# A change to a kernel

A Trainium2 kernel in raw Bass. Each change is traced through the code before it is run; then its result is given, and at the end why.

## The inputs

From the reference program:

~~~python
D_MODEL = 1024
BATCH = 1
SEQ = 256
DEPTH = 2
RMS_EPS = 1e-6
GLA_HEADS = 4
GLA_KEY_DIM = 64
GLA_VALUE_DIM = 128
GLA_GATE_RANK = 16
GLA_GATE_NORMALIZER = 16.0
GLA_CHUNK = 64
LRU_WIDTH = 512
LRU_BLOCKS = 8
LRU_CONV_WIDTH = 4
LRU_C = 8.0
DIL_PATTERNS = ((128, 1), (512, 4), (2048, 16))
N_PATTERNS = 3
DIL_HEADS = 4
DIL_HEAD_DIM = 128
ATTN_BLOCK = 128
ROPE_THETA = 500000.0
ROPE_DIMS = DIL_HEAD_DIM // 4
N_BRANCHES = 3
BRANCH_WIDTH = 512
N_EXPERTS = 16
N_GROUPS = 4
EXPERTS_PER_GROUP = N_EXPERTS // N_GROUPS
TOPK_GROUPS = 1
TOP_K = 2
EXPERT_FF = 512
MOE_BLOCK = 256
IN_SPLITS = (GLA_HEADS * GLA_KEY_DIM, GLA_HEADS * GLA_KEY_DIM, GLA_HEADS * GLA_VALUE_DIM,
             GLA_HEADS * GLA_VALUE_DIM, GLA_GATE_RANK, LRU_WIDTH, LRU_WIDTH,
             3 * N_PATTERNS * DIL_HEADS * DIL_HEAD_DIM, N_BRANCHES * D_MODEL)
IN_COLS = sum(IN_SPLITS)
kernel_name = 'hybrid_gla_rglru_dilated_moe'
~~~

The reference program's inputs, by name, type and shape:

~~~text
x: float32 [1, 256, 1024]
positions: int32 [1, 256]
norm1_gain: float32 [2, 1024]
w_in: float32 [2, 1024, 10256]
gla_gate_up: float32 [2, 16, 256]
gla_gate_bias: float32 [2, 256]
gla_out_gain: float32 [2, 128]
lru_conv_w: float32 [2, 4, 512]
lru_conv_b: float32 [2, 512]
lru_w_a: float32 [2, 8, 64, 64]
lru_b_a: float32 [2, 512]
lru_w_x: float32 [2, 8, 64, 64]
lru_b_x: float32 [2, 512]
lru_lambda: float32 [2, 512]
q_norm_gain: float32 [2, 128]
k_norm_gain: float32 [2, 128]
w_branch: float32 [2, 3, 512, 1024]
w_out: float32 [2, 1024, 1024]
norm2_gain: float32 [2, 1024]
router_w: float32 [1024, 16]
router_b: float32 [16]
w_gate: float32 [2, 16, 1024, 512]
w_up: float32 [2, 16, 1024, 512]
w_down: float32 [2, 16, 512, 1024]
~~~

## The kernel

This version passes the check below. Parts that the changes do not touch are left out, as marked.

~~~python
from contextlib import ExitStack
import numpy as np
import concourse.bass as bass
from concourse import mybir
F32 = mybir.dt.float32
F32R = mybir.dt.float32r
I32 = mybir.dt.int32
ALU = mybir.AluOpType
ACT = mybir.ActivationFunctionType
AX = mybir.AxisListType
P = 128
D = 1024
T = 256
NT = T // P
DC = D // P
DEPTH = 2
# ... lines 17 to 20 left out
WC = W // P
# ... lines 22 to 27 left out
NE, NG, FF = 16, 4, 512
FC = FF // P
CAP = 64
PAIRS = NE // 2
NPASS = T // CAP
UNIT = 4096
BLK = 1024
RING = 9
MIX_RING = 3
BASE = 1
# ... lines 38 to 51 left out
                  ("in", C_G + 2048), ("in", C_G + 2560), ("branch", 2),
                  ("out", 0), ("out", 1)])
MIX_USES = [len(MIXER_UNITS[s::MIX_RING]) for s in range(MIX_RING)]
# ... lines 55 to 61 stand in the diff
             ("g", 1, 0), ("p", 1, 0), ("g", 1, 1), ("p", 1, 1),
             ("g", 2, 0), ("g", 2, 1), ("p", 2, 0), ("p", 2, 1))
# ... lines 64 to 67 left out
PIECES = 4
PIECE = UNIT // PIECES
PLAN = [(J_VA + k, k, n) for k in range(J_G - J_VA) for n in range(PIECES)]
# ... lines 71 to 79 left out
    return max(i for i, (j, _, _) in enumerate(PLAN) if j == job)
def unit_pieces(unit):
    return max(i for i, (_, k, _) in enumerate(PLAN) if k == unit) + 1
# ... lines 83 to 85 left out
    out, at = {}, 0
    for name, width in widths:
# ... lines 88 to 100 left out
def build(nc, x, positions, const, par, gain1, gain2, w_mix, w_gate, w_up, w_down, out):
    with ExitStack() as ctx:
        def sb(name, shape, dt=F32):
            return ctx.enter_context(nc.sbuf_tensor(name, shape, dt))
        class Signal:
            def __init__(self, name, per, base=0):
                self.sem = ctx.enter_context(nc.semaphore(name))
                self.per = per
                self.base = base
            def at(self, l, k):
                return l * self.per + k + self.base
        def sem(name):
            return ctx.enter_context(nc.semaphore(name))
        ring = sb("ring", [P, MIX_RING, UNIT])
        with nc.sbuf_tensor("w_hi", [P, PIECES, PIECE], F32R) as w_hi, \
                nc.sbuf_tensor("w_lo", [P, PIECES, PIECE], F32R) as w_lo:
            pass
        ring_down = sb("ring_down", [P, 2, UNIT])
        with nc.sbuf_tensor("br_hi", [P, 2, BLK], F32R) as br_hi, nc.sbuf_tensor("br_lo", [P, 2, BLK], F32R) as br_lo:
            pass
        ring_up = sb("ring_up", [P, UNIT])
        with nc.sbuf_tensor("below_selT", [P, 4 * BLK + 512], F32), nc.sbuf_tensor("selT", [P, 2, T], F32R) as selT, \
                nc.sbuf_tensor("below_ys", [P, BLK], F32), nc.sbuf_tensor("ys_hi", [P, D], F32R) as ys_hi, \
                nc.sbuf_tensor("ys_lo", [P, D], F32R) as ys_lo, nc.sbuf_tensor("below_sel", [P, 6 * BLK], F32), \
                nc.sbuf_tensor("sel", [P, NT, 4 * CAP], F32R) as sel:
            pass
        arena = sb("arena", [P, 16 * BLK])
        with nc.sbuf_tensor("hn_hi", [P, NT, D], F32R) as hn_hi:
# ... lines 129 to 131 left out
        with nc.sbuf_tensor("hT_hi", [P, DC, T], F32R) as hT_hi, nc.sbuf_tensor("hT_lo", [P, DC, T], F32R) as hT_lo:
            pass
        ring_odd = sb("ring_odd", [P, UNIT])
        xs = sb("xs", [P, NT, D])
# ... lines 136 to 145 left out
        small = sb("small", [P, 96])
# ... lines 147 to 149 left out
        slotp = [ctx.enter_context(nc.psum_tensor(f"slot{i}", [P, 1024], F32)) for i in range(2)]
        M0 = ctx.enter_context(nc.psum_tensor("M0", [P, 1024], F32))
        M1 = ctx.enter_context(nc.psum_tensor("M1", [P, 1024], F32))
# ... lines 153 to 158 left out
        def blk(i, n=1, off=0, width=None):
            a = i * BLK + off
            return arena[:, a:a + (width or n * BLK)]
# ... lines 162 to 164 left out
        eps, one = c("eps"), c("one")
# ... lines 166 to 196 left out
        hTs = blk(4, width=FC * P)
        rank2 = blk(5, off=736, width=NE * NT).rearrange("p (e t) -> p e t", e=NE)
        gw2 = blk(5, off=768, width=NE * NT).rearrange("p (e t) -> p e t", e=NE)
        gslot = blk(5, off=800, width=2)
        def rt(i, n=NT * NE):
            return blk(5, off=32 * i, width=n)
        ss, sd, rinv = small[:, 0:2], small[:, 2:4], small[:, 4:6]
        etot = small[:, 6:14]
        asum, arinv = small[:, 14:22], small[:, 30:38]
        grinv = small[:, 85:93]
# ... lines 207 to 212 stand in the diff
        cmp4 = small[0:1, 70:74]
        mxc = small[0:1, 74:75]
        loaded = [sem(f"loaded{s}") for s in range(RING)]
        mix_loaded = [sem(f"mix_loaded{s}") for s in range(MIX_RING)]
        consts_in, more_consts_in, pos_in, x_out = sem("consts_in"), sem("more_consts_in"), sem("pos_in"), sem("x_out")
        x_in = [sem(f"x_in{t}") for t in range(NT)]
        quarter = [sem(f"quarter{n}") for n in range(PIECES)]
        gain1_in = sem("gain1_in")
        par_in, gain2_in = sem("par_in"), sem("gain2_in")
# ... lines 222 to 228 stand in the diff
        mg_hi_ready, mg_lo_ready = Signal("mg_hi_ready", 2), Signal("mg_lo_ready", 2)
        hT_hi_ready = Signal("hT_hi_ready", 2 * NT)
# ... lines 231 to 236 stand in the diff
        rw_ready, parts_ps, parts_sb = Signal("rw_ready", 1), Signal("parts_ps", NT), Signal("parts_sb", NT)
        zero_one_ready, group_known = sem("zero_one_ready"), Signal("group_known", 1)
        low_ps, low_sb, z_ps = Signal("low_ps", 1), Signal("low_sb", 1), Signal("z_ps", 1)
        z_abs, decay_exp, decay_ln = Signal("z_abs", 1), Signal("decay_exp", 1), Signal("decay_ln", 1)
        cum_ready, exps_ready, gqk_ready = Signal("cum_ready", 1), Signal("exps_ready", 1), Signal("gqk_ready", 1)
# ... lines 242 to 257 left out
        logit_ps, rt_max, rt_exp = Signal("logit_ps", 1), Signal("rt_max", 1), Signal("rt_exp", 1)
        member_ready, rank_ps, count_ps = (Signal(n, 1) for n in ("member_ready", "rank_ps", "count_ps"))
        chosen_sum = Signal("chosen_sum", 1)
        hn_hi_ready, hn_lo_ready = Signal("hn_hi_ready", NT), Signal("hn_lo_ready", NT + 1)
        sel_ready, sel_hot, xg_ps, xg_sb = sem("sel_ready"), sem("sel_hot"), sem("xg_ps"), sem("xg_sb")
# ... lines 263 to 276 stand in the diff
            return 6 * it + 4 + USED_BASE
        def pair_done(it):
            return 6 * it + 6 + USED_BASE
# ... lines 280 to 290 left out
        def source(i):
            _, k, n = PLAN[i]
            if MIXER_UNITS[k][0] == "branch":
                view = ring[:, k % MIX_RING, :].rearrange("p (c n) -> p c n", c=WC)
                half, n = n // 2, n % 2
                return view[:, 2 * n:2 * n + 2, half * 512:(half + 1) * 512]
            view = in_layout(i, ring[:, k % MIX_RING, :])
            if len(view.shape) == 2:
                return view[:, n * PIECE:(n + 1) * PIECE]
            width = view.shape[2] // PIECES
            return view[:, :, n * width:(n + 1) * width]
        def piece_of(parts, i):
            return in_layout(i, parts[:, i % PIECES, :])
        @block.sync
        def _(sp):
            x_tiles = x.rearrange("b (t p) d -> p (b t) d", p=P)
            sp.dma_start(cst[:, 0:NFIRST], const[:, 0:NFIRST]).then_inc(consts_in, 16)
            for t in range(NT):
                sp.dma_start(xs[:, t, :], x_tiles[:, t, :]).then_inc(x_in[t], 16)
# ... lines 310 to 323 left out
            sp.dma_start(cst[:, NFIRST:], const[:, NFIRST:]).then_inc(more_consts_in, 16)
            mixer_unit(0, 2)
# ... lines 326 to 332 stand in the diff
                def couple(slot, pair, stage, half):
                    src = (w_gate, w_up, w_down)[stage][l:l + 1, bass.ds(pair, 1), half:half + 1]
# ... lines 335 to 368 left out
                for q in range(RING, COUPLES):
                    sp.wait_ge(half_used, 6 * start + q - RING + 1 + USED_BASE)
# ... lines 371 to 376 left out
                end = sp.value_load(pairs_end[0:1, 0:1], min_val=PAIRS * (l + 1), max_val=DEPTH * NPASS * PAIRS)
                with sp.If(end > start + PAIRS):
                    with sp.Fori(start + PAIRS, end, 2) as it:
                        for c in range(12):
                            sp.wait_ge(half_used, 6 * it + max(c - RING + 1, 0) + USED_BASE)
                            settle(sp)
                            couple(c % RING, it // 2 % (PAIRS // 2) * 2 + c // 6, c % 6 // 2, c % 2)
                start = end
                if l + 1 < DEPTH:
                    for k, slot in ((0, RING0), (2, RING2), (1, RING1)):
                        sp.wait_ge(half_used, 6 * end - 12 + (slot + 1 if slot >= 3 else slot + RING + 1) + USED_BASE)
                        settle(sp)
# ... lines 389 to 399 stand in the diff
        @block.tensor
        def _(pe):
# ... lines 402 to 407 stand in the diff
            pe.wait_ge(consts_in, 16)
            def keep_busy(n):
                for _ in range(n):
                    mm(M0[:, 768:768 + P], ident, ident, start=True, stop=True)
            start = 0
            for l in range(DEPTH):
                def taken_wait(j):
                    pe.wait_ge(taken[j % 2].sem, taken[j % 2].at(l, j // 2 + 1))
# ... lines 416 to 424 stand in the diff
                        last.then_inc((norm1_half, job_done)[half].sem, 1)
                def first_values():
                    o = slotp[J_VA % 2]
                    for half in range(2):
                        for t in range(NT):
# ... lines 430 to 440 stand in the diff
                                                  w[:, n, cc * 512:(cc + 1) * 512], start=n == cc == k == 0,
                                                  stop=n == PIECES - 1 and cc == 1 and k == 2)
# ... lines 443 to 451 left out
                def router_parts(t):
                    for half in range(2):
# ... lines 454 to 457 left out
                        for cc in range(4 * half, 4 * half + 4):
                            g = cc % 4 * LOW
                            last = mm(M0[g:g + LOW, t * 512:t * 512 + P], rwg[:, cc, :], hT[:, cc, t * P:(t + 1) * P],
                                      start=half == 0, stop=half == 1, skip_group_check=True)
                    last.then_inc(parts_ps.sem, 1)
                def stay_busy(n):
# ... lines 464 to 470 stand in the diff
                    ends = i == last_piece(PLAN[i][0])
                    last.then_inc(job_done.sem if ends else piece_used.sem, 1)
                def channel_major(j, h_hi, h_lo, middle=None):
                    pieces = [i for i in range(len(PLAN)) if PLAN[i][0] == j]
# ... lines 475 to 477 left out
                    for n, i in enumerate(pieces):
                        parts = parts_of(i, h_hi, h_lo)
# ... lines 480 to 487 left out
                            middle()
                def time_major(j, h_hi=hT_hi, h_lo=hT_lo, between=None):
# ... lines 490 to 496 stand in the diff
                                for k, (w, h) in enumerate(((hi, h_hi), (hi, h_lo), (lo, h_hi))):
                                    last = mm(o[:, t * 512:(t + 1) * 512], h[:, 2 * n + cc, t * P:(t + 1) * P],
# ... lines 499 to 503 left out
                if l == 0:
                    keep_busy(6)
# ... lines 506 to 518 stand in the diff
                pe.wait_ge(par_in, 16 * l + 16)
                if l == 0:
                    pe.wait_ge(more_consts_in, 16)
# ... lines 522 to 538 left out
                def lru_gates(name, dst):
                    wv = q(name).rearrange("p (c n) -> p c n", c=WC)
# ... lines 541 to 552 left out
                for hh in range(2):
                    for g in range(2):
                        for t in range(NT):
                            cols = slice(g * T + t * P, g * T + (t + 1) * P)
# ... lines 557 to 695 left out
                for cc in range(WC):
                    parts = parts_of(piece0 + cc, hT_hi, hT_lo)
# ... lines 698 to 728 left out
                mm(M1[:, NE:2 * NE], ones_r[:, :], member[:, 0:NE], start=False, stop=True,
                   skip_group_check=True).then_inc(rank_ps.sem, 1)
                mm(M1[:, 512:512 + NE], ones_r[:, :], member[:, 0:NE], start=True, stop=False, skip_group_check=True)
                mm(M1[:, 512:512 + NE], ones_r[:, :], member[:, NE:2 * NE], start=False, stop=True,
                   skip_group_check=True).then_inc(count_ps.sem, 1)
                stay_busy(3)
                G0, G1 = slotp
                def gather(quad, r, first=False):
# ... lines 737 to 739 left out
                    for c2 in range(2):
                        cc = 2 * r + c2
                        o = G0[:, bank * 512 + c2 * 256:bank * 512 + (c2 + 1) * 256]
                        for t in range(NT):
                            for k, part in enumerate((hn_hi, hn_lo)):
                                if first and r in (0, 2) and c2 == 0 and t == k == 1:
                                    pe.wait_ge(hn_lo_ready.sem, hn_lo_ready.at(l, NT + r // 2))
                                last = mm(o, part[:, t, cc * P:(cc + 1) * P], sel[:, t, :],
                                          start=t == k == 0, stop=t == NT - 1 and k == 1)
# ... lines 749 to 755 stand in the diff
                    for half in range(2):
                        for k, part in enumerate((ys_hi, ys_lo)):
# ... lines 758 to 763 stand in the diff
                    gather(start // 2, r, first=True)
                def weights(c, q, it, late):
                    slot = c % RING if late else q % RING
                    pe.wait_ge(loaded[slot], couple_loaded_late(l, it, c) if late else couple_loaded(l, start, q))
                    return slot_mem(slot).rearrange("p (e n) -> p e n", e=2)
                def pair(it, odd, n=None, first=False):
                    late = n is None
                    it0 = it - odd if late else None
                    for stage in range(2):
# ... lines 773 to 778 stand in the diff
                                for i in range(2):
                                    at = (2 * odd + i) * CAP
                                    last = mm(M0[i * CAP:(i + 1) * CAP, stage * FF:(stage + 1) * FF],
                                              xgT[:, cc, at:at + CAP], wv[:, i, cc % 4 * FF:(cc % 4 + 1) * FF],
# ... lines 783 to 799 left out
                    if not first:
                        mix(it, 1 - odd, it // 2 + odd, 1)
                        if not odd:
# ... lines 803 to 822 stand in the diff
                        for r in range(4):
                            gather((start + n) // 2, r)
                    pair(start + n, n % 2, n, first=n == 0)
                    if n == PAIRS - 4:
                        pe.wait_ge(pairs_known, l + 1)
                        settle(pe)
                        end = pe.value_load(pairs_end[0:1, 0:1], min_val=PAIRS * (l + 1), max_val=DEPTH * NPASS * PAIRS)
                with pe.Fori(start + PAIRS - 2, end, 2) as it:
                    pe.wait_ge(sel_hot, it // 2 + 1 + l)
                    for r in range(4):
# ... lines 833 to 840 stand in the diff
            A = nc.scalar.activation
            act.dma_start(pos_i[:, :], positions.rearrange("b (t p) -> p (b t)", p=P),
# ... lines 843 to 845 left out
            for l in range(DEPTH):
                high_parts = [0]
                def split_ahead(j, n):
                    for i in range(high_parts[0], min(last_piece(j) + n + 1, len(PLAN))):
                        _, k, _ = PLAN[i]
                        slot = k % MIX_RING
                        if k == 0:
                            act.wait_ge(quarter[i], 16 * (l + 1))
                        elif all(PLAN[b][1] != k for b in range(i)):
                            act.wait_ge(mix_loaded[slot], arrivals(slot, l, k // MIX_RING + 1))
                        if i >= PIECES:
                            before = i - PIECES
                            if before == last_piece(PLAN[before][0]):
                                act.wait_ge(job_done.sem, job_done.at(l, PLAN[before][0] + 1))
                            else:
                                act.wait_ge(piece_used.sem, piece_used.at(l, pieces_used(before)))
                        A(piece_of(w_hi, i), source(i), ACT.Copy).then_inc(hi_ready.sem, 1)
                        high_parts[0] = i + 1
                def done(j):
                    split_ahead(j, PIECES - 1)
                    act.wait_ge(job_done.sem, job_done.at(l, j + 1))
                    return slotp[j % 2]
                def warm_sqrt():
# ... lines 869 to 887 stand in the diff
                        act.wait_ge(ready.sem, ready.at(l, (t if half == 0 else J_NORM1 + t) + 1))
# ... lines 889 to 895 stand in the diff
                A(spz, spz, ACT.Exp, scale=-1.0).then_inc(lam_exp.sem, 1)
                o = done(J_VA)
                A(va, o[:, :], ACT.Copy).then_inc(taken[J_VA % 2].sem, 1)
                act.wait_ge(low_ps.sem, low_ps.at(l, 1))
                A(h0(0, T), M0[:, 512:512 + T], ACT.Copy).then_inc(low_sb.sem, 1)
# ... lines 901 to 903 left out
                A(qk_ch[:, 512:1024], o[:, 512:1024], ACT.Copy).then_inc(taken[J_QK % 2].sem, 1)
                split_ahead(J_QK, PIECES - 2)
                act.wait_ge(z_abs.sem, z_abs.at(l, 1))
                A(cum, cum, ACT.Exp, scale=-1.0).then_inc(decay_exp.sem, 1)
                act.wait_ge(decay_exp.sem, decay_exp.at(l, 1))
                A(cum, cum, ACT.Ln, bias=one).then_inc(decay_ln.sem, 1)
# ... lines 910 to 915 left out
                A(k_dec, la, ACT.Exp, scale=-1.0 / 16).then_inc(exps_ready.sem, 1)
# ... lines 917 to 926 left out
                for cc in range(WC):
                    w = A(gate_r[:, cc * T:(cc + 1) * T], M1[:, cc * T:(cc + 1) * T], ACT.Sigmoid,
                          bias=q("b_a")[:, cc:cc + 1])
# ... lines 930 to 932 left out
                for cc in range(WC):
                    w = A(gate_i[:, cc * T:(cc + 1) * T], M0[:, cc * T:(cc + 1) * T], ACT.Sigmoid,
                          bias=q("b_x")[:, cc:cc + 1])
# ... lines 936 to 938 left out
                for cc in range(WC):
                    A(tanh_y[:, cc * T:(cc + 1) * T], gate_r[:, cc * T:(cc + 1) * T], ACT.Tanh,
                      scale=sp_pos[:, cc:cc + 1])
                split_ahead(J_OG, 3)
                for cc in range(WC):
                    w = A(gate_r[:, cc * T:(cc + 1) * T], gate_r[:, cc * T:(cc + 1) * T], ACT.Exp,
                          scale=sp_neg[:, cc:cc + 1])
# ... lines 946 to 956 left out
                A(tanh_y, tanh_y, ACT.Sqrt).then_inc(lru_sqrt.sem, 1)
                def take_qk(u):
# ... lines 959 to 962 left out
                    A(qk_raw[u], o[:, :], ACT.Copy).then_inc(taken[j % 2].sem, 1)
                    split_ahead(j, PIECES)
                def qk_stats(u):
# ... lines 966 to 976 left out
                    A(asd[u % 2], asum, ACT.Sqrt, bias=eps, scale=1.0 / DH).then_inc(att_sd.sem, 1)
# ... lines 978 to 980 left out
                A(kdT, M0[:, 0:512], ACT.Copy).then_inc(kdT_sb.sem, 1)
# ... lines 982 to 986 left out
                A(gsq, M1[:, :], ACT.Square).then_inc(go_sq.sem, 1)
                take_qk(3)
                act.wait_ge(gmean_ps.sem, gmean_ps.at(l, 1))
                A(grinv, M0[:, 0:NT * HG], ACT.Sqrt, bias=eps).then_inc(grms.sem, 1)
                qk_stats(3)
                def branch_high(n):
# ... lines 993 to 996 left out
                    A(br_hi[:, n % 2, :], br[n], ACT.Copy).then_inc(br_hi_ready.sem, 1)
                for u in range(6):
# ... lines 999 to 1002 left out
                    elif j < J_G:
# ... lines 1004 to 1006 left out
                        A(v_att[u - 2], o[:, :], ACT.Copy).then_inc(taken[j % 2].sem, 1)
                        split_ahead(j, PIECES)
                    for n in ((), (0, 1), (2,), (3,), (4,), (5,))[u]:
                        act.wait_ge(attT_ps.sem, attT_ps.at(l, n + 1))
                        A(qk_raw[n], (M0, M1)[n % 2][:, :], ACT.Copy).then_inc(attT_sb.sem, 1)
# ... lines 1012 to 1018 left out
                for i in range(len(GATE_JOBS)):
# ... lines 1020 to 1034 left out
                    if 0 <= s < STEPS:
# ... lines 1036 to 1039 left out
                        A(probT[:, 0:wide], M1[:, 0:wide], ACT.Copy).then_inc(probT_sb.sem, 1)
# ... lines 1041 to 1054 left out
                    if s < STEPS:
# ... lines 1056 to 1059 left out
                        A(prob[:, 0:wide], sc[:, 0:wide], ACT.Exp, bias=anegm, scale=ASCALE,
                          accum_out=aden).then_inc(sc_exp.sem, 1)
# ... lines 1062 to 1064 left out
                def high_part(t):
                    act.wait_ge(rinv_ready.sem, rinv_ready.at(l, t + 1))
                    A(hn_hi[:, t, :], xs[:, t, :], ACT.Copy, scale=rinv[:, t:t + 1]).then_inc(hn_hi_ready.sem, 1)
# ... lines 1068 to 1079 left out
                A(small[:, 84:85], eps, ACT.Exp)
                act.wait_ge(rt_max.sem, rt_max.at(l, 1))
                A(rt(2), rt(1), ACT.Exp).then_inc(rt_exp.sem, 1)
                A(small[:, 93:94], eps, ACT.Silu)
# ... lines 1084 to 1109 stand in the diff
            setup = [0]
            def first(ins):
# ... lines 1112 to 1125 left out
            for bits in (8, 8, 8, 24):
                scale = 2.0 ** (bits - 1 - np.floor(np.log2(abs(rest))))
                part = np.rint(rest * scale) / scale
# ... lines 1129 to 1135 left out
            v.tensor_scalar(cosb[:, :, :], cosb[:, :, :], float(np.pi / 2), None, ALU.add).then_inc(setup_act, 1)
            start = 0
            for l in range(DEPTH):
# ... lines 1139 to 1148 left out
                def inverse_rms(n, t):
                    dve.wait_ge(rms_sd.sem, rms_sd.at(l, NT * n + t + 1))
                    link(v.reciprocal(rinv[:, t:t + 1], sd[:, t:t + 1]))
# ... lines 1152 to 1167 stand in the diff
                                           in1=gain_b[:, cols], op0=ALU.mult, op1=ALU.mult).then_inc(xn_ready.sem, 1)
                def first_hT_low(t, half):
                    dve.wait_ge(hT_hi_ready.sem, hT_hi_ready.at(l, 2 * t + half + 1))
                    part = hT_hi[:, 4 * half:4 * half + 4, t * P:(t + 1) * P]
                    v.tensor_tensor(hT_lo[:, 4 * half:4 * half + 4, t * P:(t + 1) * P],
                                    slotp[t][:, half * 512:(half + 1) * 512].rearrange("p (c t) -> p c t", c=4), part,
                                    ALU.subtract).then_inc((hT_lo_half.sem, taken[t].sem)[half], 1)
# ... lines 1175 to 1177 left out
                normed(0, 1)
                inverse_rms(0, 1)
# ... lines 1180 to 1191 stand in the diff
                                       op1=ALU.max).then_inc(lam_abs.sem, 1)
                split_ahead(J_VA, 0)
                dve.wait_ge(lam_exp.sem, lam_exp.at(l, 1))
                link(v.tensor_scalar(sps, spz, 2.0, None, ALU.add))
# ... lines 1196 to 1265 left out
                def qk_norm(u):
# ... lines 1267 to 1287 left out
                    v.tensor_tensor(x2, tmp[2], tmp[3], ALU.add).then_inc(att_in.sem, 1)
# ... lines 1289 to 1338 left out
                def merged_low(half):
                    dve.wait_ge(mg_hi_ready.sem, mg_hi_ready.at(l, half + 1))
                    rows = slice(half * WC, (half + 1) * WC)
                    v.tensor_tensor(hT_lo[:, rows, :],
                                    (M0, M1)[half][:, :].rearrange("p (c t) -> p c t", c=WC),
                                    hT_hi[:, rows, :], ALU.subtract).then_inc(mg_lo_ready.sem, 1)
                for i in range(len(GATE_JOBS)):
# ... lines 1346 to 1365 left out
                    if kind == "p":
# ... lines 1367 to 1372 left out
                        else:
# ... lines 1374 to 1377 left out
                            v.tensor_tensor(mg, mg, by_tile, ALU.add).then_inc(merged_ready.sem, 1)
# ... lines 1379 to 1390 left out
                    v.tensor_copy(before_r[:, :], c("before")).then_inc(zero_one_ready, 1)
                    v.tensor_copy(ones_r[:, :], ones).then_inc(zero_one_ready, 1)
                def add_out(t):
                    j = J_OUT + t
                    o = done(j)
                    v.tensor_tensor(xs[:, t, :], xs[:, t, :], o[:, :], ALU.add).then_inc(taken[j % 2].sem, 1)
                def inverse(t):
                    dve.wait_ge(rms_sd.sem, rms_sd.at(l, NT + t + 1))
                    v.reciprocal(rinv[:, t:t + 1], sd[:, t:t + 1]).then_inc(rinv_ready.sem, 1)
# ... lines 1400 to 1408 left out
                v.scalar_tensor_tensor(out=hn_lo[:, 0, :], in0=xs[:, 0, :], scalar=rinv[:, 0:1], in1=hn_hi[:, 0, :],
                                       op0=ALU.mult, op1=ALU.subtract).then_inc(hn_lo_ready.sem, 1)
# ... lines 1411 to 1414 left out
                def router_part(t):
                    dve.wait_ge(parts_ps.sem, parts_ps.at(l, t + 1))
                    v.tensor_copy(lparts[t], M0[:, t * 512:t * 512 + P]).then_inc(parts_sb.sem, 1)
# ... lines 1418 to 1439 left out
                v.tensor_tensor(e16(1), e16(1), per_tile(red[0]), ALU.subtract).then_inc(rt_max.sem, 1)
# ... lines 1441 to 1481 left out
                v.tensor_reduce(red[5], e16(3), AX.X, ALU.add).then_inc(chosen_sum.sem, 1)
# ... lines 1483 to 1487 left out
                def choose(e, base):
                    v.tensor_tensor(hot, c("iota")[:, bass.ds(base, CAP)].unsqueeze(1).unsqueeze(1)
                                    .broadcast_to((P, NT, 4, CAP)),
                                    rank2[:, bass.ds(e, 4), :].rearrange("p e t -> p t e").unsqueeze(3)
                                    .broadcast_to((P, NT, 4, CAP)), ALU.is_equal).then_inc(sel_hot, 1)
                def weigh(it, e):
                    dve.wait_ge(sel_hot, it // 2 + 1 + l)
                    v.tensor_tensor(selw.rearrange("p t (e s) -> p t e s", e=4), hot,
                                    gw2[:, bass.ds(e, 4), :].rearrange("p e t -> p t e").unsqueeze(3)
                                    .broadcast_to((P, NT, 4, CAP)), ALU.mult).then_inc(sel_ready, 1)
# ... lines 1498 to 1531 left out
                end = dve.value_load(pairs_end[0:1, 0:1], min_val=PAIRS * (l + 1), max_val=DEPTH * NPASS * PAIRS)
                def add_mix(n, t):
                    dve.wait_ge(mix_ps, NT * n + t)
                    v.tensor_tensor(xs[:, t, :], xs[:, t, :], (slotp[1], M1)[t][:, :], ALU.add)\
                        .then_inc(x_add[t], 1)
                def pair(it, odd, n=None, first=False):
                    dve.wait_ge(silu_ready, it + 1)
                    dve.wait_ge(half_used, up_done(it))
                    v.tensor_tensor(hs, silu_g, M0[:, FF:2 * FF], ALU.mult).then_inc(h_ready, 1)
                    if not first:
                        for t in range(NT):
                            add_mix(it, t)
                    if not odd:
                        dve.wait_ge(selT_ps, it // 2 + 1)
                        wT = slotp[0][:, 512:1024].rearrange("p (i t) -> p i t", i=2)
                        v.tensor_scalar(selT[:, :, :], wT, 0.0, None, ALU.is_gt)
# ... lines 1548 to 1559 stand in the diff
                            take_gather((start + n) // 2, r)
                    pair(start + n, n % 2, n, first=n == 0)
                with dve.Fori(start + PAIRS - 2, end, 2) as it:
                    for r in range(4):
# ... lines 1564 to 1573 stand in the diff
    k = np.zeros((P, NCONST), np.float32)
    def put(name, value):
        a, b = CONST[name]
# ... lines 1577 to 1601 left out
def parameters(a):
    k = np.zeros((DEPTH, P, NPAR), np.float32)
    for l in range(DEPTH):
# ... lines 1605 to 1607 left out
        def cols(v):
# ... lines 1609 to 1636 left out
        for u, (kind, at) in enumerate(MIXER_UNITS):
# ... lines 1638 to 1641 left out
def kernel(**inputs):
# ... lines 1643 to 1652 left out
    for name in ("w_gate", "w_up", "w_down"):
        rows = a[name].shape[2] // P
        halves = a[name].reshape(DEPTH, PAIRS, 2, 2, rows // 2, P, -1).transpose(0, 1, 3, 5, 2, 4, 6)
# ... lines 1656 to 1663 left out
~~~

## The check

Each version is built for the chip and then run in the instruction-level simulator with its race detector on. The run must end, and the outputs must be finite and agree with the reference within bounds. A version can fail by a data race, a semaphore race, a deadlock, NaN or inf, wrong values, a read of memory that it has not written, or a refusal by the build. The simulator fills memory that was never written with NaN and refuses most reads of bytes that still belong to an earlier tile.

## Change 1, to the kernel above

~~~diff
--- before.py
+++ after.py
@@ -55,7 +55,7 @@
 MIX_USES[0] -= 1
 STAGES = 3
 COUPLES = 2 * STAGES * PAIRS
-USED_BASE, LOADED_BASE = 12, 32
+USED_BASE, LOADED_BASE, Y_BASE = 12, 32, 3
 RING0, RING1, RING2 = 5, 2, 4
 J_NORM1, J_VA, J_QK, J_XB, J_YB, J_OG, J_Q, J_K, J_V, J_G = 0, 2, 3, 4, 5, 6, 7, 10, 13, 16
 GATE_JOBS = (("g", 0, 0), ("p", 0, 0), ("g", 0, 1), ("p", 0, 1),
@@ -207,6 +207,7 @@
         asd = (small[:, 22:30], small[:, 76:84])
         amax, anegm, aden, arden = (small[:, 38 + i:39 + i] for i in range(4))
         posf = small[:, 42:44]
+        ss_left = small[:, 94:96]
         spz, sps, sp2, spp, sp_neg, sp_pos = (small[:, 44 + 4 * i:48 + 4 * i] for i in range(6))
         total_pairs = small[0:1, 68:69]
         npass = small[0:1, 69:70]
@@ -222,7 +223,8 @@
         setup_step, setup_act, rope_ready = sem("setup_step"), sem("setup_act"), sem("rope_ready")
         pairs_known = sem("pairs_known")
         job_done = Signal("job_done", JOBS)
-        hi_ready, lo_ready = Signal("hi_ready", len(PLAN)), Signal("lo_ready", len(PLAN))
+        hi_ready, lo_ready = Signal("hi_ready", len(PLAN)), Signal("lo_ready", len(PLAN) - 1)
+        first_lo = Signal("first_lo", 1)
         piece_used = Signal("piece_used", pieces_used(len(PLAN) - 1))
         br_hi_ready, br_lo_ready = Signal("br_hi_ready", 3), Signal("br_lo_ready", 3)
         mgT_ps = Signal("mgT_ps", 2)
@@ -231,6 +233,7 @@
         norm1_half, hT_lo_half = Signal("norm1_half", NT), Signal("hT_lo_half", NT)
         taken = [Signal(f"taken{i}", JOBS // 2, BASE) for i in range(2)]
         dve_step = Signal("dve_step", 85)
+        rms_part = sem("rms_part")
         rms_sq, rms_sd = Signal("rms_sq", 2 * NT), Signal("rms_sd", 2 * NT)
         xn_ready, rinv_ready = Signal("xn_ready", 2 * NT), Signal("rinv_ready", NT)
         tr_half, hT_half = Signal("tr_half", NT), Signal("hT_half", NT)
@@ -263,14 +266,22 @@
         half_used, silu_ready, h_ready = sem("half_used"), sem("silu_ready"), sem("h_ready")
         hT_ps, hT_sb, selT_ps, selT_sb = sem("hT_ps"), sem("hT_sb"), sem("selT_ps"), sem("selT_sb")
         y_half, y_hi_ready, y_lo_ready = sem("y_half"), sem("y_hi_ready"), sem("y_lo_ready")
-        mix_ps = sem("mix_ps")
+        mix_ps, mix_early = sem("mix_ps"), Signal("mix_early", NT)
+        x_half = [sem(f"x_half{t}") for t in range(NT)]
         x_add = [sem(f"x_add{t}") for t in range(NT)]
         block = ctx.enter_context(nc.Block())
         settled = sem("settled")
         def settle(eng):
             eng.sem_inc(settled, 1)
+        def wait_low(eng, l, i):
+            ready, n = (first_lo, 1) if i == 0 else (lo_ready, i)
+            eng.wait_ge(ready.sem, ready.at(l, n))
         def arrivals(slot, l, k):
             return 16 * (l * MIX_USES[slot] + k - (slot == 0))
+        def y_parts(odd, late):
+            if late and odd:
+                return ((0, 512, slotp[1][:, 0:512]), (512, 768, slotp[1][:, 512:768]), (768, D, M0[:, 0:256]))
+            return ((0, 512, slotp[1][:, 0:512]), (512, D, slotp[1][:, 512:D]))
         def gate_done(it):
             return 6 * it + 2 + USED_BASE
         def up_done(it):
@@ -326,7 +337,9 @@
             start = 0
             for l in range(DEPTH):
                 def unit_used(k):
-                    sp.wait_ge(lo_ready.sem, lo_ready.at(l, unit_pieces(k)))
+                    if k == 0:
+                        wait_low(sp, l, 0)
+                    wait_low(sp, l, unit_pieces(k) - 1)
                 sp.wait_ge(x_add[NT - 1], start + BASE)
                 settle(sp)
                 sp.dma_start(g2[:, :], gain2[l]).then_inc(gain2_in, 16)
@@ -389,11 +402,17 @@
                         mixer_unit(l + 1, k)
                         if k == 0:
                             sp.dma_start(prm[:, :], par[l + 1]).then_inc(par_in, 16)
-            for t in range(NT):
-                sp.wait_ge(x_add[t], start + BASE)
-                settle(sp)
-                sp.dma_start(out.rearrange("b (t p) d -> p (b t) d", p=P)[:, t, :], xs[:, t, :]).then_inc(x_out, 16)
-            sp.wait_ge(x_out, 16 * NT)
+            out_tiles = out.rearrange("b (t p) d -> p (b t) d", p=P)
+            for half in range(2):
+                for t in range(NT):
+                    if half == 0:
+                        sp.wait_ge(x_half[t], DEPTH)
+                    else:
+                        sp.wait_ge(x_add[t], start + BASE)
+                    settle(sp)
+                    cols = slice(half * 512, (half + 1) * 512)
+                    sp.dma_start(out_tiles[:, t, cols], xs[:, t, cols]).then_inc(x_out, 16)
+            sp.wait_ge(x_out, 16 * 2 * NT)
             sp.wait_ge(par_in, 16 * DEPTH)
             sp.wait_ge(gain1_in, 16 * DEPTH)
             sp.wait_ge(gain2_in, 16 * DEPTH)
@@ -402,6 +421,7 @@
             mm = nc.tensor.matmul
             for s in (taken[0].sem, taken[1].sem, *x_add, mix_ps):
                 pe.sem_inc(s, BASE)
+            pe.sem_inc(y_lo_ready, Y_BASE)
             pe.sem_inc(half_used, USED_BASE)
             for s in loaded[0:3]:
                 pe.sem_inc(s, LOADED_BASE)
@@ -416,9 +436,9 @@
                 def open_slot(j):
                     pe.wait_ge(taken[j % 2].sem, taken[j % 2].at(l, j // 2))
                     return slotp[j % 2]
-                def norm1_transposes(t):
+                def norm1_transposes(t, halves=(0, 1)):
                     o = open_slot(J_NORM1 + t)
-                    for half in range(2):
+                    for half in halves:
                         pe.wait_ge(xn_ready.sem, xn_ready.at(l, 2 * t + half + 1))
                         for cc in range(4 * half, 4 * half + 4):
                             last = nc.tensor.transpose(o[:, cc * P:(cc + 1) * P], xn[:, t, cc * P:(cc + 1) * P], ident)
@@ -430,11 +450,12 @@
                             if half == 0:
                                 pe.wait_ge(hT_lo_half.sem, hT_lo_half.at(l, t + 1))
                                 if t == 1:
+                                    norm1_transposes(1, (1,))
                                     taken_wait(J_NORM1)
                             else:
                                 taken_wait(J_NORM1 + t)
                             for n in range(2 * half, 2 * half + 2):
-                                pe.wait_ge(lo_ready.sem, lo_ready.at(l, n + 1))
+                                wait_low(pe, l, n)
                                 for cc in range(2):
                                     for k, (w, h) in enumerate(((w_hi, hT_hi), (w_hi, hT_lo), (w_lo, hT_hi))):
                                         last = mm(o[:, t * 512:(t + 1) * 512], h[:, 2 * n + cc, t * P:(t + 1) * P],
@@ -464,7 +485,7 @@
                     for _ in range(n):
                         mm(slotp[1][:, 0:P], ident, ident, start=True, stop=True)
                 def parts_of(i, h_hi, h_lo):
-                    pe.wait_ge(lo_ready.sem, lo_ready.at(l, i + 1))
+                    wait_low(pe, l, i)
                     hi, lo = piece_of(w_hi, i), piece_of(w_lo, i)
                     return (hi, h_hi), (hi, h_lo), (lo, h_hi)
                 def piece_done(i, last):
@@ -490,7 +511,7 @@
                     pieces = [i for i in range(len(PLAN)) if PLAN[i][0] == j]
                     o = open_slot(j)
                     for n, i in enumerate(pieces):
-                        pe.wait_ge(lo_ready.sem, lo_ready.at(l, i + 1))
+                        wait_low(pe, l, i)
                         hi, lo = w_hi[:, i % PIECES, :], w_lo[:, i % PIECES, :]
                         for t in range(NT):
                             for cc in range(2):
@@ -506,13 +527,13 @@
                     pe.wait_ge(x_in[0], 16)
                     keep_busy(2)
                 else:
-                    keep_busy(3)
+                    keep_busy(6)
                 pe.wait_ge(rms_sd.sem, rms_sd.at(l, 1))
                 keep_busy(3)
                 norm1_transposes(0)
                 pe.wait_ge(rms_sd.sem, rms_sd.at(l, NT))
                 keep_busy(1)
-                norm1_transposes(1)
+                norm1_transposes(1, (0,))
                 pe.wait_ge(hT_hi_ready.sem, hT_hi_ready.at(l, 1))
                 keep_busy(2)
                 first_values()
@@ -749,7 +770,7 @@
                     last.then_inc(xg_ps, 1)
                 def mix(n, odd, quads, t):
                     if t == 0:
-                        pe.wait_ge(y_lo_ready, 2 * n)
+                        pe.wait_ge(y_lo_ready, 3 * n + Y_BASE)
                         pe.wait_ge(selT_sb, quads)
                     pe.wait_ge(x_add[1], n)
                     o = (G1, M1)[t]
@@ -758,6 +779,19 @@
                             last = mm(o[:, half * 512:(half + 1) * 512], selT[:, odd, t * P:(t + 1) * P],
                                       part[:, half * 512:(half + 1) * 512], start=k == 0, stop=k == 1)
                     last.then_inc(mix_ps, 1)
+                def last_mix(n, quads):
+                    pe.wait_ge(selT_sb, quads)
+                    pe.wait_ge(x_add[1], n)
+                    for i, (a, b) in enumerate(((0, 512), (512, 768), (768, 1024))):
+                        pe.wait_ge(y_lo_ready, 3 * n - 2 + i + Y_BASE)
+                        for t in range(NT):
+                            for k, part in enumerate((ys_hi, ys_lo)):
+                                last = mm((G1, M1)[t][:, a:b], selT[:, 1, t * P:(t + 1) * P], part[:, a:b],
+                                          start=k == 0, stop=k == 1, skip_group_check=True)
+                            if i == 0:
+                                last.then_inc(mix_early.sem, 1)
+                            elif i == 2:
+                                last.then_inc(mix_ps, 1)
                 pe.wait_ge(hn_lo_ready.sem, hn_lo_ready.at(l, 1))
                 pe.wait_ge(sel_hot, start // 2 + 1 + l)
                 for r in range(4):
@@ -773,6 +807,8 @@
                         for h in range(2):
                             idx = 2 * stage + h
                             wv = weights(6 * odd + idx, None if late else 6 * n + idx, it0, late)
+                            if late and not odd and idx == 0:
+                                pe.wait_ge(y_lo_ready, 3 * it + Y_BASE)
                             for cc in range(4 * h, 4 * h + 4):
                                 if stage == 0 and cc % 4 == 0:
                                     pe.wait_ge(xg_sb, it // 2 * 4 + cc // 2 + 2)
@@ -803,20 +839,22 @@
                             choice_transposes()
                     pe.wait_ge(hT_sb, it + 1)
                     pe.wait_ge(x_add[0], it + BASE)
+                    def down(part, wv, o, a, b):
+                        for f in range(2 * part, 2 * part + 2):
+                            for i in range(2):
+                                at = f % 2 * D
+                                last = mm(o[i * CAP:(i + 1) * CAP, :], hTs[:, f * P + i * CAP:f * P + (i + 1) * CAP],
+                                          wv[:, i, at + a:at + b], start=f == 0, stop=f == FC - 1,
+                                          skip_group_check=True)
+                        return last
                     for part in range(2):
                         wv = weights(6 * odd + 4 + part, None if late else 6 * n + 4 + part, it0, late)
-                        for half in range(2):
-                            for f in range(2 * part, 2 * part + 2):
-                                for i in range(2):
-                                    at = f % 2 * D + half * 512
-                                    last = mm(G1[i * CAP:(i + 1) * CAP, half * 512:(half + 1) * 512],
-                                              hTs[:, f * P + i * CAP:f * P + (i + 1) * CAP],
-                                              wv[:, i, at:at + 512], start=f == 0, stop=f == FC - 1,
-                                              skip_group_check=True)
-                            if half == 1:
+                        for a, b, o in y_parts(odd, late):
+                            last = down(part, wv, o, a, b)
+                            if b == D:
                                 last.then_inc(half_used, 1)
                             elif part == 1:
-                                last.then_inc(y_half, 1)
+                                last.then_inc(y_half, 1 if late and odd else 2)
                 for n in range(PAIRS - 2):
                     if n % 2 == 0 and n:
                         pe.wait_ge(sel_hot, (start + n) // 2 + 1 + l)
@@ -833,8 +871,7 @@
                         gather(it // 2, r)
                     pair(it, 0)
                     pair(it + 1, 1)
-                for t in range(NT):
-                    mix(end, 1, end // 2, t)
+                last_mix(end, end // 2)
                 start = end
         @block.scalar
         def _(act):
@@ -869,19 +906,32 @@
                     A(small[:, 84:85], eps, ACT.Sqrt)
                 def norm_stats(n, t):
                     A(blk(5 + t), xs[:, t, :], ACT.Square, accum_out=ss[:, t:t + 1]).then_inc(rms_sq.sem, 1)
-                    act.wait_ge(rms_sq.sem, rms_sq.at(l, NT * n + t + 1))
+                    act.wait_ge(rms_sq.sem, rms_sq.at(l, NT * (n + l) + t + 1))
                     A(sd[:, t:t + 1], ss[:, t:t + 1], ACT.Sqrt, bias=eps, scale=1.0 / D).then_inc(rms_sd.sem, 1)
-                if l:
+                def norm_stats_by_half(t):
+                    act.wait_ge(x_half[t], l)
+                    A(blk(14 + t, width=512), xs[:, t, 0:512], ACT.Square, accum_out=ss_left[:, t:t + 1])\
+                        .then_inc(rms_sq.sem, 1)
+                    act.wait_ge(rms_sq.sem, rms_sq.at(l, 2 * t + 1))
+                    A(ss_left[:, t:t + 1], ss_left[:, t:t + 1], ACT.Identity, bias=eps, scale=1.0 / D)\
+                        .then_inc(rms_part, 1)
+                    act.wait_ge(x_add[t], start + BASE)
+                    A(blk(14 + t, off=512, width=512), xs[:, t, 512:D], ACT.Square, accum_out=ss[:, t:t + 1])\
+                        .then_inc(rms_sq.sem, 1)
+                    act.wait_ge(rms_sq.sem, rms_sq.at(l, 2 * t + 2))
+                    act.wait_ge(rms_part, t + 1)
+                    A(sd[:, t:t + 1], ss[:, t:t + 1], ACT.Sqrt, bias=ss_left[:, t:t + 1], scale=1.0 / D)\
+                        .then_inc(rms_sd.sem, 1)
+                if l == 0:
+                    warm_sqrt()
+                else:
                     split_ahead(J_VA, 1 - PIECES)
-                warm_sqrt()
-                if l:
-                    split_ahead(J_VA, 2 - PIECES)
                 for t in range(NT):
                     if l == 0:
                         act.wait_ge(x_in[t], 16)
+                        norm_stats(0, t)
                     else:
-                        act.wait_ge(x_add[t], start + BASE)
-                    norm_stats(0, t)
+                        norm_stats_by_half(t)
                 for t in range(NT):
                     for half in range(2):
                         ready = (norm1_half, job_done)[half]
@@ -889,7 +939,7 @@
                         A(hT_hi[:, 4 * half:4 * half + 4, t * P:(t + 1) * P],
                           slotp[t][:, half * 512:(half + 1) * 512].rearrange("p (c t) -> p c t", c=4), ACT.Copy)\
                             .then_inc(hT_hi_ready.sem, 1)
-                    split_ahead(J_VA, 1 - PIECES + t)
+                    split_ahead(J_VA, 1 + l - PIECES + t)
                 split_ahead(J_VA, 0)
                 act.wait_ge(par_in, 16 * l + 16)
                 act.wait_ge(lam_abs.sem, lam_abs.at(l, 1))
@@ -1084,26 +1134,34 @@
                 act.wait_ge(pairs_known, l + 1)
                 settle(act)
                 end = act.value_load(pairs_end[0:1, 0:1], min_val=PAIRS * (l + 1), max_val=DEPTH * NPASS * PAIRS)
-                def pair(it, odd):
+                def pair(it, odd, late=False):
                     act.wait_ge(half_used, gate_done(it))
                     A(silu_g, M0[:, 0:FF], ACT.Silu).then_inc(silu_ready, 1)
                     act.wait_ge(hT_ps, it + 1)
                     A(hTs, slotp[0][:, 0:FC * P], ACT.Copy).then_inc(hT_sb, 1)
+                    if late and odd:
+                        warm_sqrt()
                     act.wait_ge(selT_sb, it // 2 + 1)
-                    for half in range(2):
-                        s = slice(half * 512, (half + 1) * 512)
-                        if half:
+                    parts = y_parts(odd, late)
+                    for i, (a, b, o) in enumerate(parts):
+                        if b == D:
                             act.wait_ge(half_used, pair_done(it))
                         else:
-                            act.wait_ge(y_half, it + 1)
-                        A(ys_hi[:, s], slotp[1][:, s], ACT.Copy, scale=gslot[:, odd:odd + 1])\
-                            .then_inc(y_hi_ready, 1)
+                            act.wait_ge(y_half, 2 * it + i + 4 - len(parts))
+                        A(ys_hi[:, a:b], o, ACT.Copy, scale=gslot[:, odd:odd + 1])\
+                            .then_inc(y_hi_ready, 2 if i and len(parts) == 2 else 1)
                 for n in range(PAIRS - 2):
                     pair(start + n, n % 2)
                 with act.Fori(start + PAIRS - 2, end, 2) as it:
-                    pair(it, 0)
-                    pair(it + 1, 1)
+                    pair(it, 0, late=True)
+                    pair(it + 1, 1, late=True)
                 start = end
+        @block.gpsimd
+        def _(pool):
+            for l in range(1, DEPTH):
+                pool.wait_ge(hi_ready.sem, hi_ready.at(l, 1))
+                nc.gpsimd.tensor_tensor(piece_of(w_lo, 0), source(0), piece_of(w_hi, 0), ALU.subtract)\
+                    .then_inc(first_lo.sem, 1)
         @block.vector
         def _(dve):
             v = nc.vector
@@ -1152,16 +1210,14 @@
                 def first_low(l):
                     dve.wait_ge(hi_ready.sem, hi_ready.at(l, 1))
                     v.tensor_tensor(piece_of(w_lo, 0), source(0), piece_of(w_hi, 0), ALU.subtract)\
-                        .then_inc(lo_ready.sem, 1)
-                low_parts = [0]
+                        .then_inc(first_lo.sem, 1)
+                low_parts = [1]
                 def split_ahead(j, n):
                     for i in range(low_parts[0], min(last_piece(j) + n + 1, len(PLAN))):
                         dve.wait_ge(hi_ready.sem, hi_ready.at(l, i + 1))
                         v.tensor_tensor(piece_of(w_lo, i), source(i), piece_of(w_hi, i), ALU.subtract)\
                             .then_inc(lo_ready.sem, 1)
                         low_parts[0] = i + 1
-                if l:
-                    low_parts[0] = 1
                 def normed(t, half):
                     cols = slice(half * 512, (half + 1) * 512)
                     v.scalar_tensor_tensor(out=xn[:, t, cols], in0=xs[:, t, cols], scalar=rinv[:, t:t + 1],
@@ -1180,12 +1236,17 @@
                 normed(1, 0)
                 first_hT_low(0, 0)
                 normed(1, 1)
-                split_ahead(J_VA, 1 - PIECES)
-                first_hT_low(0, 1)
-                first_hT_low(1, 0)
-                split_ahead(J_VA, 2 - PIECES)
+                if l == 0:
+                    first_low(0)
+                    first_hT_low(0, 1)
+                    first_hT_low(1, 0)
+                    split_ahead(J_VA, 2 - PIECES)
+                else:
+                    split_ahead(J_VA, 2 - PIECES)
+                    first_hT_low(1, 0)
+                    first_hT_low(0, 1)
+                    split_ahead(J_VA, 3 - PIECES)
                 first_hT_low(1, 1)
-                split_ahead(J_VA, 2 - PIECES)
                 dve.wait_ge(par_in, 16 * l + 16)
                 v.memset(xpad[:, :, 0:TAPS - 1], 0.0).then_inc(pad_ready.sem, 1)
                 v.scalar_tensor_tensor(out=spz, in0=q("lam"), scalar=-1.0, in1=q("lam"), op0=ALU.mult,
@@ -1548,12 +1609,12 @@
                         v.tensor_reduce(gslot, wT, AX.X, ALU.add).then_inc(selT_sb, 1)
                         select(it + 2) if n is None else select(it + 2, 2 * n + 4)
                     dve.wait_ge(selT_sb, it // 2 + 1)
-                    for half in range(2):
-                        s = slice(half * 512, (half + 1) * 512)
-                        dve.wait_ge(y_hi_ready, 2 * it + half + 1)
-                        v.scalar_tensor_tensor(out=ys_lo[:, s], in0=slotp[1][:, s], scalar=gslot[:, odd:odd + 1],
-                                               in1=ys_hi[:, s], op0=ALU.mult, op1=ALU.subtract)\
-                            .then_inc(y_lo_ready, 1)
+                    parts = y_parts(odd, n is None)
+                    for i, (a, b, o) in enumerate(parts):
+                        dve.wait_ge(y_hi_ready, 3 * it + (i + 1 if len(parts) == 3 else 2 * i + 1))
+                        v.scalar_tensor_tensor(out=ys_lo[:, a:b], in0=o, scalar=gslot[:, odd:odd + 1],
+                                               in1=ys_hi[:, a:b], op0=ALU.mult, op1=ALU.subtract)\
+                            .then_inc(y_lo_ready, 2 if i and len(parts) == 2 else 1)
                 for n in range(PAIRS - 2):
                     if n % 2 == 0 and n:
                         for r in range(4):
@@ -1564,10 +1625,14 @@
                         take_gather(it // 2, r)
                     pair(it, 0)
                     pair(it + 1, 1)
-                if l + 1 < DEPTH:
-                    first_low(l + 1)
-                for t in range(NT):
-                    add_mix(end, t)
+                for t, half in ((0, 0), (0, 1), (1, 0), (1, 1)) if l + 1 < DEPTH else ((0, 0), (1, 0), (0, 1), (1, 1)):
+                    if half == 0:
+                        dve.wait_ge(mix_early.sem, mix_early.at(l, t + 1))
+                    else:
+                        dve.wait_ge(mix_ps, NT * end + t)
+                    cols = slice(half * 512, (half + 1) * 512)
+                    v.tensor_tensor(xs[:, t, cols], xs[:, t, cols], (slotp[1], M1)[t][:, cols], ALU.add)\
+                        .then_inc((x_half[t], x_add[t])[half], 1)
                 start = end
                 assert step[0] == dve_step.per, step[0]
 def constants(router_w, router_b):
~~~

### Trace

1. Hunks in order.
- 55: adds Y_BASE=3.
- 207: ss_left = small[:, 94:96].
- 222: lo_ready per becomes len(PLAN)-1; first_lo is new.
- 231: rms_part is new.
- 263: mix_early, x_half, wait_low and y_parts (three column ranges for a late odd pair, the last in M0).
- 326, 389: unit_used goes through wait_low; the output leaves by halves.
- 402: y_lo_ready gets its base of 3.
- 416, 430: norm1_transposes takes halves; the second half of t=1 moves into first_values.
- 464, 490: wait_low replaces lo_ready waits.
- 506: busy counts change, and the early call is norm1_transposes(1, (0,)).
- 749 to 833: y_lo_ready counts by 3; adds last_mix, a late wait and down().
- 869, 889: ACT statistics by half in layer 1; split_ahead(J_VA, 1 + l - PIECES + t).
- 1084: ACT pair by parts; a Pool block makes piece 0's low part in layer 1.
- 1152 to 1564: DVE order of low parts, y_lo parts and residual adds by half.

2. rms_sq counts. Signal per = 4. Layer 0: norm_stats(0,t) waits 1, 2 and norm_stats(1,t) waits 3, 4. Layer 1: norm_stats_by_half waits 4+1 to 4+4, then norm_stats(1,t) waits 4 + 2*(1+1) + t + 1 = 9, 10. The increments before these are four plus four plus one or two, so the counts match. rms_part reaches t+1 in the only layer that uses it.

3. ss_left. The printed columns of small are 85:93 (grinv), 84, 93 and now 94:96, and the tensor has 96 columns. accum_out writes each column before Identity reads it, behind `rms_sq.at(l, 2 * t + 1)`. The Sqrt's bias waits on rms_part. This holds.

4. first_lo and lo_ready. `ready, n = (first_lo, 1) if i == 0 else (lo_ready, i)`: piece 1 needs lo_ready 1, piece 3 needs 3, and per = len(PLAN)-1 fits since low_parts starts at 1. Layer 0's first_lo comes from DVE's first_low(0), layer 1's from Pool, giving 1 and then 2. Pool's operands are all SBUF: source(0) in ring, w_hi and w_lo. The refill of unit 0 waits for both signals, because unit_used(0) waits low 0 and then low 3. The Pool read is covered.

5. y_half and y_lo_ready. A two-part pair adds 2 to y_half at its first part, and ACT waits 2*it + 0 + 4 - 2 = 2*it + 2: with it=0 that is 2. A three-part pair adds 1 and 1, and the waits are 2*it+1 and 2*it+2. y_hi_ready goes 1 then 2 for two parts (3 per pair), with waits 3*it+1 and 3*it+3 requested as 2*i+1. Three parts wait 3*it+1, +2, +3. last_mix waits 3*n-2+i+3 with base 3, so for the last pair it asks for its first, second and third part. The arithmetic agrees.

6. M0[:, 0:256] as a y target. It holds the gate product of the same pair. The down matmuls follow `pe.wait_ge(hT_sb, it + 1)`, which follows the hs product and hence silu_g, so ACT's read of M0's gate half is finished. The next even late pair writes M0 behind `pe.wait_ge(y_lo_ready, 3 * it + Y_BASE)`, which orders it after the readers.

7. Start of layer 0: can PE, ACT and DVE still advance after the transpose moved? PE runs norm1_transposes(0), both halves: norm1_half 1, job_done 1. Then `norm1_transposes(1, (0,))`: it waits xn_ready 3, given by DVE's normed(1,0), and gives norm1_half 2. It does not give job_done 2, since `(norm1_half, job_done)[half]` sends that only for half 1. After `hT_hi_ready` 1, PE enters first_values.

8. first_values, half=0, t=0: wait hT_lo_half 1, which DVE's first_hT_low(0,0) gives. Then n=0: wait_low(pe,0,0), first_lo ≥ 1. Then n=1: wait_low(pe,0,1), lo_ready ≥ 1, the low part of piece 1. Only at half=0, t=1, later on the same in-order PE stream, stands `norm1_transposes(1, (1,))`, the sole source of job_done 2 at this stage.

9. Who gives lo_ready 1? DVE's layer-0 order is first_hT_low(0,0), normed(1,1), first_low(0), first_hT_low(0,1), first_hT_low(1,0), split_ahead(J_VA, 2 - PIECES). J_VA's last piece is 3 (first_values consumes n=0..3, and unit 0 uses quarter[0..3]). The range is therefore (1, 3-2+1=2), which is piece 1. It first does `dve.wait_ge(hi_ready.sem, hi_ready.at(l, i + 1))`, hi_ready ≥ 2. first_hT_low(1,0) needs hT_hi_ready 3, which norm1_half 2 allows, so DVE does reach this wait.

10. Who gives hi_ready 2? ACT in layer 0 makes no piece before the loop: only warm_sqrt and norm_stats. At t=0 it copies both halves (norm1_half 1, job_done 1), then split_ahead(J_VA, 1+0-4+0 = -3): range(0, 1), piece 0 only. hi_ready = 1. At t=1, half 0, it waits norm1_half 2, met. At t=1, half 1, it waits `ready.at(l, J_NORM1 + t + 1)` = job_done 2. Piece 1 comes only afterwards, from split_ahead(J_VA, -2), which stands outside the half loop.

11. Is another path open? job_done has base 0, and the PE increments before this point number one. hi_ready is raised only by ACT's split_ahead in the printed code. lo_ready has no base, and first_lo is a separate semaphore, so piece 0 cannot satisfy it. The cycle closes: PE waits lo_ready 1 → DVE waits hi_ready 2 → ACT waits job_done 2 → PE's transposes behind the first wait. In the earlier code both halves of t=1 were transposed before first_values, so ACT reached piece 1.

12. Layer 1 by comparison: ACT makes piece 0 before the statistics, and after t=0 split_ahead(J_VA, 1+1-4+0 = -2) makes piece 1, ahead of its wait for job_done's second step. DVE makes piece 1's low part after normed(1,1). The cycle is absent there, but layer 0 comes first.

13. Remaining places. Squares go into blk(14+t) behind x_half; mix_early follows all of the last pair's matmuls on PE, but the other tenants of these blocks are in left-out lines. The output DMA for half 0 waits x_half ≥ DEPTH and the other half waits x_add; the total is 16*2*NT, four DMAs. Nothing there comes earlier than layer 0's start. The Trainium skill's TensorE page keeps matmuls in program order, with only LDWEIGHTS pulled ahead, and a semaphore wait holds the later transposes back.

14. Weighing: the cycle of step 11 depends on no timing and occurs in the first layer, before any output is produced. The left-out lines would need another source of job_done, hi_ready or lo_ready to undo it. The forecast is that the run stops in a deadlock with PE, ACT and DVE waiting on one another.

Verdict before the run: it deadlocks (chance of passing: 4 in 100).

### Result

The version deadlocked.

~~~text
DeadlockException: Deadlock detected!
simulate(): machine quiescent with 34 timeline(s) still parked — deadlock:
  core 0 I-6570: parked on SemWait { wait: SyncWait { sync_type: semaphore, id: 129, ant_name: Some("job_done"), wait_mode: sem_ge_imm, wait_value: Some(2), wait_reg: None }, receive_overhead_ns: 8 }
  core 0 I-69: parked on SemWait { wait: SyncWait { sync_type: semaphore, id: 131, ant_name: Some("lo_ready"), wait_mode: sem_ge_imm, wait_value: Some(3), wait_reg: None }, receive_overhead_ns: 0 }
  core 0 I-7933: parked on SemWait { wait: SyncWait { sync_type: semaphore, id: 130, ant_name: Some("hi_ready"), wait_mode: sem_ge_imm, wait_value: Some(101), wait_reg: None }, receive_overhead_ns: 35 }
  core 0 I-7985: parked on SemWait { wait: SyncWait { sync_type: semaphore, id: 130, ant_name: Some("hi_ready"), wait_mode: sem_ge_imm, wait_value: Some(2), wait_reg: None }, receive_overhead_ns: 7 }
[cut]
~~~

## Trying a fix

Step 11 found this fault: `job_done` 2 is ACT's wait and `hi_ready` 2 is DVE's; PE's `lo_ready` 1 is in the cut part. `lo_ready` 3 (SP) and `hi_ready` 101 (Pool) only follow. ACT must make piece 1 before it waits for `job_done` 2.

~~~diff
--- before.py
+++ after.py
@@ -940,5 +940,5 @@
                           slotp[t][:, half * 512:(half + 1) * 512].rearrange("p (c t) -> p c t", c=4), ACT.Copy)\
                             .then_inc(hT_hi_ready.sem, 1)
-                    split_ahead(J_VA, 1 + l - PIECES + t)
+                    split_ahead(J_VA, 2 - PIECES + t)
                 split_ahead(J_VA, 0)
                 act.wait_ge(par_in, 16 * l + 16)
~~~

In layer 0 ACT now makes pieces 0 and 1 after t=0, so `hi_ready` 2, `lo_ready` 1, the moved transposes and `job_done` 2 follow in turn. Layer 1 keeps its old range. ACT now waits for `quarter[1]` earlier, likely a load that depends on no later engine. The larger risk is a second fault that the deadlock hid, such as a left-out tenant of `blk(14 + t)`; the printed counts agree. Chance of passing: 85 in 100.

The patched version passed the check.

The run confirms that the ring is open and that no hidden fault shows in the simulator; the patched version was not run on a chip. It cures the fault and keeps the late transposes in both layers. In layer 0 ACT's t=1 copies now stand behind `quarter[1]` and piece 1. "ACT must make piece 1" is too strong: moving PE's layer 0 transposes back also breaks the ring. PE's wait for `lo_ready` 1 is not in the printed part of the message; it follows from step 8. That SP owns `lo_ready` 3 rests on left-out calls of `unit_used`, and that Pool owns 101 rests on left-out `PLAN` lines.

## Why change 1 failed

The rule is from the code: each engine runs its waits in program order, so an increment that stands behind a wait cannot help to satisfy it. A chip would hang too: the Trainium skill's debugging page names unsatisfiable semaphore waits as a cause of hangs.

The trace in hindsight. The forecast of a deadlock was right, and steps 7 to 11 decided it.

Step 3 is false in "The printed columns of small are 85:93 (grinv), 84, 93 and now 94:96": columns such as 0:14, 14:22, 22:42, 44:75 and 76:84 are printed too. None of them overlaps 94:96, so its conclusion stands.

The pass of the patched version shows no fault in the half-wise statistics, the y parts and the Pool subtraction, which steps 2 to 6 closed. Step 13 left the tenants of `blk(14 + t)` to left-out lines, and the run showed no race there.

To carry over. When work that raises one semaphore is moved behind a wait on the same engine, follow that wait through every engine in each layer's own order, since layer 0 and layer 1 may produce the needed piece at different points.
